# A change to a kernel

A Trainium2 kernel in raw Bass. Each change is traced through the code before it is run; then its result is given, and at the end why.

## The inputs

From the reference program:

~~~python
D_MODEL = 1024
BATCH = 1
SEQ = 512
DEPTH = 1
GRID_W = 64
HEAD_DIM = 64
ATTN_HEADS = 8
ATTN_KV_HEADS = 2
ATTN_GROUP = ATTN_HEADS // ATTN_KV_HEADS
ROPE_THETA = 10000.0
Q_BLOCK = 128
HGRN_HEADS = 8
HGRN_KEY_DIM = 64
HGRN_VAL_DIM = 64
HGRN_CHUNK = 32
ATTN_WIDTH = ATTN_HEADS * HEAD_DIM
KV_WIDTH = ATTN_KV_HEADS * HEAD_DIM
HGRN_KW = HGRN_HEADS * HGRN_KEY_DIM
HGRN_VW = HGRN_HEADS * HGRN_VAL_DIM
D_FF = 2816
NORM_EPS = 1e-6
IN_SPLITS = (ATTN_WIDTH, KV_WIDTH, KV_WIDTH, HGRN_KW, HGRN_KW, HGRN_KW, HGRN_VW, HGRN_VW, D_MODEL, D_MODEL)
IN_WIDTH = 3 * KV_WIDTH + ATTN_WIDTH - KV_WIDTH + 3 * HGRN_KW + 2 * HGRN_VW + 2 * D_MODEL
kernel_name = "hybrid_gqa_axial_hgrn2_macaron"
_drawn_inputs = setup_inputs
def setup_inputs(seed: int = 0) -> dict:
    key = jax.random.key(seed)
    ks = jax.random.split(key, 20)
    f32 = jnp.float32
    def w(k, shape, fan_in):
        return jax.random.normal(k, shape, f32) * (fan_in ** -0.5)
    def gain(k, shape):
        return 1.0 + 0.02 * jax.random.normal(k, shape, f32)
    return {
        "x": jax.random.normal(ks[0], (BATCH, SEQ, D_MODEL), f32),
        "ffn1_norm_g": gain(ks[1], (DEPTH, D_MODEL)),
        "ffn1_w_gate": w(ks[2], (DEPTH, D_MODEL, D_FF), D_MODEL),
        "ffn1_w_up": w(ks[3], (DEPTH, D_MODEL, D_FF), D_MODEL),
        "ffn1_w_down": w(ks[4], (DEPTH, D_FF, D_MODEL), D_FF),
        "mix_norm_g": gain(ks[5], (DEPTH, D_MODEL)),
        "w_in": w(ks[6], (DEPTH, D_MODEL, IN_WIDTH), D_MODEL),
        "q_norm_g": gain(ks[7], (DEPTH, HEAD_DIM)),
        "k_norm_g": gain(ks[8], (DEPTH, HEAD_DIM)),
        "hgrn_lb_logits": 0.1 * jax.random.normal(ks[9], (2, DEPTH + 1, HGRN_KW), f32),
        "hgrn_out_norm_g": gain(ks[10], (DEPTH, HGRN_VW)),
        "w_branch_attn": w(ks[11], (DEPTH, ATTN_WIDTH, D_MODEL), ATTN_WIDTH),
        "w_branch_hgrn": w(ks[12], (DEPTH, HGRN_VW, D_MODEL), HGRN_VW),
        "w_out": w(ks[13], (DEPTH, D_MODEL, D_MODEL), D_MODEL),
        "ffn2_norm_g": gain(ks[14], (DEPTH, D_MODEL)),
        "ffn2_w_gate": w(ks[15], (DEPTH, D_MODEL, D_FF), D_MODEL),
        "ffn2_w_up": w(ks[16], (DEPTH, D_MODEL, D_FF), D_MODEL),
        "ffn2_w_down": w(ks[17], (DEPTH, D_FF, D_MODEL), D_FF),
        "final_norm_g": gain(ks[18], (D_MODEL,)),
    }
def setup_inputs(seed=0):
    import zlib
    import numpy as np
    out = dict(_drawn_inputs(seed))
    spreads = {}
    factors = {'ffn1_norm_g': 5.869,
     'mix_norm_g': 5.759,
     'q_norm_g': 8.0,
     'k_norm_g': 8.0,
     'hgrn_lb_logits': 8.0,
     'hgrn_out_norm_g': 8.0,
     'ffn2_norm_g': 7.548,
     'final_norm_g': 2.91}
    for name, (base, spread) in spreads.items():
        noise = np.random.default_rng([zlib.crc32(name.encode()), seed]).standard_normal(out[name].shape)
        drawn = base * np.exp(spread * noise) if base else spread * noise
        out[name] = __import__('jax').numpy.asarray(drawn.astype(out[name].dtype))
    for name, factor in factors.items():
        out[name] = (out[name] * factor).astype(out[name].dtype)
    return out
~~~

## The kernel

This version passes the check below. Parts that the changes do not touch are left out, as marked.

~~~python
from contextlib import ExitStack
import numpy as np
import concourse.bass as bass
from concourse import mybir
F32 = mybir.dt.float32
F32R = mybir.dt.float32r
I32 = mybir.dt.int32
U32 = mybir.dt.uint32
ALU = mybir.AluOpType
ACT = mybir.ActivationFunctionType
AX = mybir.AxisListType
P = 128
D, S, FF = 1024, 512, 2816
HD = 64
NH, NKV = 8, 2
HH = 8
CHUNK = 32
SUPER = 2 * CHUNK
NSUP = S // SUPER
EPS = 1e-6
ROOT_D = D ** -0.5
KT = D // P
FT = FF // P
ST = S // P
# ... lines 25 to 27 left out
PAIRS = HH // 2
# ... lines 29 to 40 left out
V_TILES = {i: w for w, i in enumerate(i for i, (kind, _) in enumerate(PROJ) if kind in ("av", "hi"))}
# ... lines 42 to 46 left out
TILES = 2 * PAIRS
SCRATCH = 2048
ITEMS = 4 * ST
MIX_CONSTS = [("cos", S), ("sin", S), ("keep", S), ("mask", 2 * P), ("head_mean", P)]
MIX_COLS = sum(w for _, w in MIX_CONSTS)
def build(nc, xT_in, up1, down1, proj, gates, branch, wout, up2, down2, mix_const, small_const, gains, gain_row, lb_logits, x_spill, out):
    with ExitStack() as ctx:
        def sb(name, shape, dt=F32):
            return ctx.enter_context(nc.sbuf_tensor(name, shape, dt))
        def sem(name):
            return ctx.enter_context(nc.semaphore(name))
        small = sb("small", [P, 2 * P])
        ones, ident = small[:, 0:P], small[:, P:2 * P]
        gain = sb("gain", [P, 40])
        fac = sb("fac", [P, 2, NSUP, 2])
        gq8 = sb("gq8", [P, 1])
        lbl = sb("lbl", [P, 2, HH])
        lb, one_minus_lb, lb_minus_one = (sb(n, [P, HH]) for n in ("lb", "one_minus_lb", "lb_minus_one"))
        lbt = sb("lbt", [P, 2, HH])
        neg_max, prob_sum = sb("neg_max", [P, ITEMS, 2]), sb("prob_sum", [P, ITEMS, 2])
        inv_sum = sb("inv_sum", [P, ITEMS, 2])
        tok_sum = sb("tok_sum", [P, ST, 2])
        tok_b, tok_v, tok_y, tok_t = (sb(n, [P, ST]) for n in ("tok_b", "tok_v", "tok_y", "tok_t"))
# ... lines 70 to 75 stand in the diff
        w_hi, w_lo = sb("w_hi", [P, W_SLOTS, DW], F32R), sb("w_lo", [P, W_SLOTS, DW], F32R)
        rs = sb("rs", [P, S])
        sq_sum = sb("sq_sum", [P, S])
        sq = sb("sq", [P, S])
        REGION = 110 * 1024
        region_at = nc.sbuf_base
        sb("region", [P, REGION // 4])
        assert big_at % LINE == 0 and region_at % LINE == 0
        ffn_words = 2 * FT * S
        def at(name, kib, shape, dt=F32):
            n = 4 * int(np.prod(shape[1:]))
            assert kib * 1024 + n <= REGION, name
            return nc.alloc_sbuf_tensor_at(name, shape, dt, offset=region_at + int(kib * 1024))
        assert ffn_words * 4 <= 88 * 1024
        g_hi, g_lo = at("g_hi", 0, [P, FT, S], F32R), at("g_lo", 44, [P, FT, S], F32R)
        rs_t = at("rs_t", 94, [P, S])
        gn, sg, un = at("gn", 88, [P, S]), at("sg", 90, [P, S]), at("un", 92, [P, S])
        x_tok = at("x_tok", 94, [P, ST, D])
        out_gain = xT[:, 0:2, :].rearrange("p a b -> p (a b)")
        forget = at("forget", 0, [P, HH, S])
        yb = at("yb", 0, [P, 2 * PAIRS, S], F32R)
        ya_hi, ya_lo = at("ya_hi", 16, [P, 4, S], F32R), at("ya_lo", 24, [P, 4, S], F32R)
        hq, hgate = at("hq", 32, [P, 4, S]), at("hgate", 40, [P, 4, S])
        v_h = at("v_h", 48, [P, ST, S])
        consts = at("consts", 56, [P, MIX_COLS])
        c = {}
        col = 0
        for name, width in MIX_CONSTS:
            c[name] = consts[:, col:col + width]
            col += width
# ... lines 106 to 112 stand in the diff
        q_sq, q_ms, q_rs, q_t = (at(n, 87 + 2 * i, [P, S]) for i, n in enumerate(("q_sq", "q_ms", "q_rs", "q_t")))
        silu_tmp = [q_sq, q_ms, q_rs, q_t]
        k_in = [at("k_in0", 64, [P, S]), sq_sum]
        b_cum = [at("b_cum0", 66, [P, S]), at("b_cum1", 68, [P, S])]
        q_pad = [at("q_pad0", 78, [P, 7, S])[:, 0:7:6, :], xT[:, 6:8, :]]
        k_sc = [at("k_sc0", 70, [P, S]), at("k_sc1", 72, [P, S])]
        q_sc, k_end = at("q_sc", 74, [P, S]), at("k_end", 76, [P, S])
        k_nat = [at("k_nat0", 80, [P, ST, P]), at("k_nat1", 88, [P, ST, P])]
        kq_far = at("kq_far", 82, [P, NSUP, 2, CHUNK])
        state = [at("state0", 84, [P, HD, NSUP]), at("state1", 86, [P, HD, NSUP])]
        sc_m = [at("sc_m0", 96, [P, 2, S]), at("sc_m1", 100, [P, 2, S])]
        decay = [at("decay0", 104, [P, S])[:], at("decay1", 106, [P, S])[:]]
        spare = at("spare", 108, [P, 1, S])
        o_ms, o_rs = at("o_ms", 92, [P, S]), at("o_rs", 94, [P, S])
        o_t = at("o_t", 56, [P, S])
        o_u = at("o_u", 58, [P, S])
        m_hi, m_lo = at("m_hi", 66, [P, KT, S], F32R), at("m_lo", 48, [P, KT, S], F32R)
        places = {"x": xT, "hq": hq, "hgate": hgate, "spare": spare, "k_in0": k_in[0][:].unsqueeze(1),
                  "k_in1": k_in[1][:].unsqueeze(1)}
        gate_at = [places[name][:, n, :] for name, n in GATE_PLACES]
        ps = ctx.enter_context(nc.psum_tensor("ps", [P, 8, S], F32))
        UP_BANKS, RES_BANKS, MEAN_BANK, Y_BANKS = (0, 2), 4, 6, (6, 7)
        XT_BANKS, TOK_BANKS = (4, 5, 7), (4, 0)
# ... lines 136 to 140 left out
        hh_done, h_done, mean_done = sem("hh_done"), sem("h_done"), sem("mean_done")
# ... lines 142 to 152 left out
        s_done, nm_done, p_done, pt_done = sem("s_done"), sem("nm_done"), sem("p_done"), sem("pt_done")
        pta_done, ptb_done, pv_done = sem("pta_done"), sem("ptb_done"), sem("pv_done")
# ... lines 155 to 157 left out
        d1_done, d3_done = sem("d1_done"), sem("d3_done")
        fd_done, fac_done, kfar_done, qfar_done = sem("fd_done"), sem("fac_done"), sem("kfar_done"), sem("qfar_done")
        e5_done = sem("e5_done")
        e1_done, e2_done, e3_done, e4_done = sem("e1_done"), sem("e2_done"), sem("e3_done"), sem("e4_done")
# ... lines 162 to 165 left out
        ocp_done, pad_zeroed = sem("ocp_done"), sem("pad_zeroed")
# ... lines 167 to 169 left out
        spilled, x_back, sgate_done = sem("spilled"), sem("x_back"), sem("sgate_done")
# ... lines 171 to 180 left out
        head_rows = (slice(0, HD), slice(HD, P))
# ... lines 182 to 184 left out
        def _(sp):
            def x_part(n):
                sp.dma_start(xT[:, n, :], xT_in[:, n, :]).then_inc(x_loaded[n], 16)
            def weight_part(i, h):
                part = slice(PART * h, PART * (h + 1))
# ... lines 190 to 225 left out
            for t in range(ST):
                if t < ST - 1:
# ... lines 228 to 231 left out
            sp.wait_ge(out_stored, 16 * 2 * ST)
        @block.gpsimd
        def _(pool):
# ... lines 235 to 256 left out
            def to_end(u):
# ... lines 258 to 262 left out
                nc.gpsimd.tensor_tensor(fac[:, u % 2, :, :], upper, lower, ALU.subtract).then_inc(fd_done, 1)
                if u == 0:
                    pool.wait_ge(pt_done, 2 * ITEMS)
                else:
                    pool.wait_ge(kt_done, u)
                end = b3[:, :, 0 if u % 2 else SUPER - 1]
                nc.gpsimd.tensor_tensor(supers(k_end[:]), end.unsqueeze(2).to_broadcast([P, NSUP, SUPER]), b3,
                                        ALU.subtract).then_inc(d3_done, 1)
            def query(u):
                pool.wait_ge(e1_done, u + 1)
                pool.wait_ge(sil_done, u // 2 + 1)
                nc.gpsimd.tensor_tensor(q_sc[:], q_sc[:], hq[:, u // 2, :], ALU.mult).then_inc(qs_done, 1)
                pool.wait_ge(qs_done, u + 1)
                pool.wait_ge(fac_done, u + 1)
                late = 1 - u % 2
                nc.gpsimd.tensor_tensor(kq_far[:, :, late, :], supers(q_sc[:])[:, :, CHUNK * late:CHUNK * (late + 1)],
                                        fac[:, u % 2, :, late].unsqueeze(2).to_broadcast([P, NSUP, CHUNK]), ALU.mult).then_inc(qfar_done, 1)
            def key_to_end(u):
                pool.wait_ge(e3_done, u + 1)
                pool.wait_ge(k_done, u + 1)
                nc.gpsimd.tensor_tensor(k_end[:], k_end[:], k_in[u % 2][:], ALU.mult).then_inc(ke_done, 1)
            def gate_outputs(t):
# ... lines 285 to 292 stand in the diff
            to_end(0)
# ... lines 294 to 302 stand in the diff
                key_to_end(u + 1)
                if u and u % 2 == 0:
                    gate_outputs(u // 2 - 1)
                if u + 2 < TILES:
                    to_end(u + 2)
            gate_outputs(PAIRS - 1)
            pool.wait_ge(mean_done, 2)
            for n in range(KT):
                accumulate(n == 0, 16 + n)
            pool.wait_ge(grow_loaded, 16)
            for t in range(ST):
                pool.wait_ge(tsq_done, t + 1)
                nc.gpsimd.tensor_tensor(x_tok[:, t, 0:S], x_tok[:, t, 0:S], out_gain[:, 0:S], ALU.mult).then_inc(tgain_done, 1)
        @block.scalar
        def _(act):
            A = nc.scalar.activation
            for i in range(FIRST_UNITS):
                act.dma_start(raw[:, i, 0:PART], up1[i, :, 0:PART]).then_inc(part_loaded[0][i], 16)
            nc.scalar.preload_act_table_set("natural_log_exp_and_others")
            act.dma_start(xT[:, 1, :], xT_in[:, 1, :]).then_inc(x_loaded[1], 16)
            act.dma_start(raw[:, 0, PART:2 * PART], up1[0, :, PART:2 * PART]).then_inc(part_loaded[1][0], 16)
# ... lines 324 to 326 left out
            def split_hi(cst, it=0, width=None):
# ... lines 328 to 333 left out
                A(w_hi[:, cst % 4, 0:width], raw[:, cst % 2, 0:width], ACT.Copy).then_inc(hi_done, 1)
            def x_tile(r, it, q, split):
# ... lines 336 to 340 left out
                if split:
                    A(h_hi[:, n, :], xT[:, n, :], ACT.Copy,
                      scale=gain[:, bass.ds(8 * r + n, 1)]).then_inc(hh_done, 1)
            def x_to_tokens(groups):
                for g in groups:
                    act.wait_ge(xt_done, g + 1)
                    A(x_tok[:, g // 2, S * (g % 2):S * (g % 2 + 1)], ps[:, XT_BANKS[g % 3], :], ACT.Copy).then_inc(xtok_done, 1)
            def down_tokens():
# ... lines 349 to 352 left out
                for t in range(ST):
                    act.wait_ge(res_done, t + 1)
                    A(xT[:, 2 + t, :], x_tok[:, t, 0:S], ACT.Square, scale=ROOT_D, accum_out=tok_sum[:, t, 0:1]).then_inc(tsq_done, 1)
                    for u in range(FT // 2 + 3 * t, min(FT, FT // 2 + 3 * t + 3)):
                        split_hi(base + u + AHEAD)
                for t in range(ST):
                    act.wait_ge(res_done, ST + t + 1)
                    A((xT[:, 6, :], xT[:, 7, :], sq[:], sq_sum[:])[t], x_tok[:, t, S:D], ACT.Square, scale=ROOT_D,
# ... lines 361 to 363 left out
                    act.wait_ge(tsq_done, ST + t + 1)
                    A(tok_y[:, t:t + 1], tok_sum[:, t, 1:2], ACT.Ln, bias=tok_b[:, t:t + 1]).then_inc(tln_done, 1)
                    act.wait_ge(tln_done, t + 1)
                    A(tok_y[:, t:t + 1], tok_y[:, t:t + 1], ACT.Exp, scale=-0.5).then_inc(ty_done, 1)
                    act.wait_ge(trs_done, t + 1)
                    act.wait_ge(tgain_done, t + 1)
                    A(x_tok[:, t, 0:S], x_tok[:, t, 0:S], ACT.Copy, scale=tok_y[:, t:t + 1]).then_inc(out_act, 1)
                act.wait_ge(out_act, ST)
                act.dma_start(out[ST - 1, :, 0:S], x_tok[:, ST - 1, 0:S]).then_inc(out_stored, 16)
            def rms_estimate(m):
                act.wait_ge(mean_done, m + 1)
                A(sq[:], ps[:, MEAN_BANK, :], ACT.Copy, scale=1.0 / D, bias=EPS).then_inc(rv_done, 1)
# ... lines 376 to 378 left out
                A(rs[:], rs[:], ACT.Exp, scale=-0.5).then_inc(ry_done, 1)
            def ffn(k):
                base, f0 = BASE[f"up{k}"], FT * (k - 1)
                def up_body(it, first=False, groups=()):
                    for q in range(2):
# ... lines 384 to 394 left out
                        A(g_hi[:, 2 * it + q, :], un[:], ACT.Copy).then_inc(ghi_done, 1)
# ... lines 396 to 417 left out
                with act.Fori(0, KT // 2 - 1) as it:
                    down_body(it)
                down_body(KT // 2 - 1)
            def first_parts(h):
                part = slice(PART * h, PART * (h + 1))
                for i in range(FIRST_UNITS):
                    act.wait_ge(raw_loaded[i] if h == PARTS - 1 else part_loaded[h][i], 16)
                    A(w_hi[:, i, part], raw[:, i, part], ACT.Copy).then_inc(first_hi, 1)
            first_parts(0)
            act.wait_ge(const_loaded, 16)
            for n in range(KT):
                act.wait_ge(x_loaded[n], 16)
                A(h_hi[:, n, :], xT[:, n, :], ACT.Copy, scale=gain[:, n:n + 1]).then_inc(hh_done, 1)
                if n in PART_BEHIND:
                    first_parts(PART_BEHIND.index(n) + 1)
            for n in range(KT):
                if n >= 3:
                    act.wait_ge(sum_done, n - 1)
                A((sq, un)[n % 2][:] if n else sq_sum[:], xT[:, n, :], ACT.Square).then_inc(sq_done, 1)
                if n == 2:
                    split_hi(2)
# ... lines 439 to 447 stand in the diff
                    if q:
                        act.wait_ge(pt_done, 2 * q - 1 + a)
                    A(prob[:, a, :], ps[:, 2 + a, :], ACT.Exp, bias=neg_max[:, q, a:a + 1],
                      accum_out=prob_sum[:, q, a:a + 1]).then_inc(p_done, 1)
            def normalize_probs(q):
                act.wait_ge(inv_done, q + 1)
# ... lines 454 to 460 stand in the diff
                for j in range(HH):
                    A(forget[:, j, :], forget[:, j, :], ACT.Sigmoid).then_inc(fs_done, 1)
                    if j >= 4:
                        act.wait_ge(sil_done, j - 3)
                    A(silu_tmp[j % 4][:], (hq, hgate)[j // 4][:, j % 4, :], ACT.Sigmoid).then_inc(sl_done, 1)
                nc.scalar.preload_act_table_set("natural_log_exp_and_others")
            act.dma_start(consts[:], mix_const).then_inc(mix_loaded, 16)
            act.wait_ge(h_done, 16)
            act.dma_start(x_spill, xT[:]).then_inc(spilled, 16)
            nc.scalar.preload_act_table_set("natural_log_exp_and_others")
            base = BASE["proj"]
            for i, (kind, t) in enumerate(PROJ):
                if i == 2:
                    act.wait_ge(lb_ready, 1)
                    A(lbt[:], lbt[:], ACT.Exp).then_inc(lb_exp, 1)
                if 3 <= i <= 7:
                    m = i - 3
                    act.wait_ge(qms_done, m + 1)
                    if m:
                        act.wait_ge(qn_done, m)
                    A(q_ms[:], ps[:, 4, :], ACT.Copy, bias=EPS).then_inc(qeps_done, 1)
# ... lines 482 to 484 left out
                    A(q_rs[:], q_rs[:], ACT.Exp, scale=-0.5).then_inc(qr_done, 1)
                if 0 <= i - FIRST_ITEM - 1 < ITEMS:
# ... lines 487 to 498 left out
                if w is not None:
                    act.wait_ge(vt_done, w + 1)
                    vt = ps[:, 7, :].rearrange("p (a b) -> p a b", b=P)
                    A(v_a[:] if w == 0 else v_h[:, :, P * (w - 1):P * w], vt, ACT.Copy).then_inc(vn_done, 1)
                q = i - FIRST_ITEM
                if q >= 6 and q % 4 == 2:
                    y_hi(q // 4 - 1)
                if q >= 1:
                    prob_t_copy(q - 1)
                if 0 <= q < ITEMS:
                    exp_scores(q)
            gate_base = BASE["gates"]
            def log_f(u):
                if u >= 2:
                    act.wait_ge(ks_done, u - 1)
                    act.wait_ge(ke_done, u - 1)
                else:
                    act.wait_ge(s_done, 2 * ITEMS)
                act.wait_ge(fs_done, u + 1)
                A(k_in[u % 2][:], forget[:, u, :], ACT.Identity, bias=one_minus_lb[:, u:u + 1],
                  scale=lb_minus_one[:, u:u + 1]).then_inc(k_done, 1)
                A(forget[:, u, :], forget[:, u, :], ACT.Ln, bias=lb[:, u:u + 1], scale=one_minus_lb[:, u:u + 1]).then_inc(lf_done, 1)
# ... lines 521 to 544 stand in the diff
                act.wait_ge(oms_done, t + 1)
                A(o_ms[:], ps[:, 6, :], ACT.Copy, bias=EPS).then_inc(oeps_done, 1)
                act.wait_ge(oeps_done, t + 1)
                A(o_rs[:], o_ms[:], ACT.Ln).then_inc(act_seq, 1)
                act.wait_ge(act_seq, 5 + t + 1)
                A(o_rs[:], o_rs[:], ACT.Exp, scale=-0.5).then_inc(or_done, 1)
                act.wait_ge(or_done, t + 1)
                A(o_u[:], o_rs[:], ACT.Square).then_inc(oy_done, 1)
            def yb_hi(t):
                act.wait_ge(on_done, t + 1)
                A(yb[:, 2 * t, :], o_u[:], ACT.Copy).then_inc(ybhi_done, 1)
            def keys_to_sbuf(u):
                act.wait_ge(kt_done, u + 1)
                if u:
                    act.wait_ge(con_done, u)
                else:
                    act.wait_ge(zero_done, 6)
                for b, tokens in enumerate(head_rows):
                    A(k_nat[b][tokens, :, :].rearrange("p j c -> p (j c)"), ps[tokens, 6, :], ACT.Copy).then_inc(kn_done, 1)
            def outputs_to_sbuf(t):
                act.wait_ge(o_done, 2 * t + 2)
                if t:
                    act.wait_ge(on_done, t)
                for a, rows in enumerate(head_rows):
                    out = o_t[rows, :].rearrange("p (j b c) -> p j b c", b=2, c=P)
                    for b, from_rows in enumerate(head_rows):
                        A(out[:, :, b, :], ps[from_rows, 7, 2 * P * a:2 * P * (a + 1)].rearrange("p (j c) -> p j c", c=P),
                          ACT.Copy).then_inc(ocp_done, 1)
# ... lines 573 to 604 left out
            norm_exp(PAIRS - 1)
            yb_hi(PAIRS - 1)
            split_hi(gate_base + GATES_LAST[1] + AHEAD)
            base = BASE["branch"]
            for n in range(KT):
# ... lines 610 to 615 left out
                A(m_hi[:, n, :], gate_at[2 * n], ACT.Copy).then_inc(mhi_done, 1)
                if n == 4:
                    act.wait_ge(mlo_done, 4)
                    act.wait_ge(spilled, 16)
# ... lines 620 to 631 left out
        def _(dve):
            V = nc.vector
            seq = [0]
            def link(ins):
                seq[0] += 1
                ins.then_inc(dve_seq, 1)
                dve.wait_ge(dve_seq, seq[0])
            def tt(out, a, b, op):
                return V.tensor_tensor(out, a, b, op)
            def stt(out, a, s, b, op0, op1):
                return V.scalar_tensor_tensor(out, a, s, b, op0, op1)
# ... lines 643 to 669 left out
            def token_residual(t, half):
                out = x_tok[:, t, S * half:S * (half + 1)]
                stt(out, ps[:, TOK_BANKS[half] + t, :], 0.5, out, ALU.mult, ALU.add).then_inc(res_done, 1)
            def down_tokens():
# ... lines 674 to 676 left out
                dve.wait_ge(xtok_done, 2 * ST)
                dve.wait_ge(unit_done, base + half_units + W_CREDIT)
                for t in range(ST):
# ... lines 680 to 683 left out
                dve.wait_ge(tsq_done, ST)
                V.tensor_scalar(tok_b[:], tok_sum[:, :, 0], EPS, None, ALU.add).then_inc(tv_done, 1)
# ... lines 686 to 689 left out
                for t in range(ST):
                    col = slice(t, t + 1)
# ... lines 692 to 695 left out
                    dve.wait_ge(tsq_done, ST + t + 1)
                    link(V.tensor_scalar(tok_v[:, col], tok_sum[:, t, 1:2], tok_b[:, col], -0.5, ALU.add, ALU.mult))
# ... lines 698 to 700 left out
                finish(ST - 1)
# ... lines 702 to 745 left out
            def first_parts(h):
                part = slice(PART * h, PART * (h + 1))
# ... lines 748 to 750 left out
            def first_sum(n):
                dve.wait_ge(sq_done, n + 1)
                dve.wait_ge(sum_done, n)
                tt(sq_sum[:], sq_sum[:], (sq, un)[n % 2][:], ALU.add).then_inc(sum_done, 1)
            first_parts(0)
            for n in range(KT):
                h_tile(0, 0, n)
                if n in PART_BEHIND:
                    first_parts(PART_BEHIND.index(n) + 1)
            dve.wait_ge(sq_done, 1)
            dve.sem_inc(sum_done, 1)
            first_sum(1)
            split_lo(2)
            for n in range(2, KT):
                first_sum(n)
            ffn(1)
            def y_lo(t):
                dve.wait_ge(yahi_done, t + 1)
                tt(ya_lo[:, t, :], ps[:, Y_BANKS[t % 2], :], ya_hi[:, t, :].bitcast(F32), ALU.subtract).then_inc(yalo_done, 1)
            def inverse_sums(q):
                dve.wait_ge(p_done, 2 * q + 2)
                V.reciprocal(inv_sum[:, q, :], prob_sum[:, q, :]).then_inc(inv_done, 1)
# ... lines 773 to 779 stand in the diff
                        V.reduce_max(neg_max[:, q, a:a + 1], ps[:, 2 + a, :], AX.X, negate=True).then_inc(nm_done, 1)
            def lower_bound():
                dve.wait_ge(lb_loaded, 16)
                link(tt(lb[:], lbl[:, 0, :], lbl[:, 1, :], ALU.max))
                tt(lbt[:, 0, :], lbl[:, 0, :], lb[:], ALU.subtract)
                tt(lbt[:, 1, :], lbl[:, 1, :], lb[:], ALU.subtract).then_inc(lb_ready, 1)
                V.tensor_scalar(gq8[:], gain[:, 32:33], HD ** -0.5, None, ALU.mult)
                dve.wait_ge(lb_exp, 1)
                link(tt(lb[:], lbt[:, 0, :], lbt[:, 1, :], ALU.add))
                link(V.reciprocal(lb[:], lb[:]))
                link(tt(lb[:], lb[:], lbt[:, 0, :], ALU.mult))
                link(V.tensor_scalar(one_minus_lb[:], lb[:], -1.0, 1.0, ALU.mult, ALU.add))
                link(V.tensor_scalar(lb_minus_one[:], lb[:], -1.0, None, ALU.add))
            def silu(j):
                dve.wait_ge(sl_done, j + 1)
                if j < 4:
                    tt(hq[:, j, :], hq[:, j, :], silu_tmp[j][:], ALU.mult).then_inc(sil_done, 1)
                else:
                    stt(hgate[:, j - 4, :], hgate[:, j - 4, :], gain[:, 30 + j:31 + j], silu_tmp[j - 4][:],
                        ALU.mult, ALU.mult).then_inc(sil_done, 1)
            base = BASE["proj"]
            for i, (kind, t) in enumerate(PROJ):
# ... lines 802 to 810 left out
                if 0 <= i - FIRST_ITEM - 1 < ITEMS:
# ... lines 812 to 838 left out
            def gate_evac(g):
                if g == 0:
                    dve.wait_ge(spilled, 16)
# ... lines 842 to 845 left out
            def cumulate(u):
                b, turn = b_cum[u % 2], slice(None, None, -1 if u % 2 else 1)
                dve.wait_ge(lf_done, u + 1)
                V.tensor_tensor_scan(b[:, turn], c["keep"], forget[:, u, turn], 0.0, ALU.mult, ALU.add).then_inc(b_done, 1)
                dve.wait_ge(b_done, u + 1)
                b3 = chunks(b[:])
                mid = b3[:, :, CHUNK // 2 if u % 2 else CHUNK // 2 - 1]
                tt(chunks(k_sc[u % 2][:]), b3, mid.unsqueeze(2).to_broadcast([P, 2 * NSUP, CHUNK]), ALU.subtract).then_inc(d1_done, 1)
            def normalize(t):
                dve.wait_ge(oy_done, t + 1)
                link(stt(o_u[:], o_u[:], -0.5, o_ms[:], ALU.mult, ALU.mult))
                link(stt(o_rs[:], o_u[:], 1.5, o_rs[:], ALU.add, ALU.mult))
                dve.wait_ge(og_done, t + 1)
                tt(o_u[:], o_t[:], o_rs[:], ALU.mult).then_inc(on_done, 1)
                dve.wait_ge(on_done, t + 1)
            def yb_lo(t):
                dve.wait_ge(ybhi_done, t + 1)
                tt(yb[:, 2 * t + 1, :], o_u[:], yb[:, 2 * t, :].bitcast(F32), ALU.subtract).then_inc(yblo_done, 1)
                dve.wait_ge(yblo_done, t + 1)
            def query_key(u):
                par = u % 2
                dve.wait_ge(e2_done, u + 1)
                dve.wait_ge(k_done, u + 1)
                tt(k_sc[par][:], k_sc[par][:], k_in[par][:], ALU.mult).then_inc(ks_done, 1)
                dve.wait_ge(ks_done, u + 1)
                dve.wait_ge(fac_done, u + 1)
                tt(kq_far[:, :, par, :], supers(k_sc[par][:])[:, :, CHUNK * par:CHUNK * (par + 1)],
# ... lines 873 to 880 stand in the diff
                    tt(q_pad[u % 2][rows, a, :], b_cum[u % 2][rows, :], hq[rows, u // 2, :], ALU.mult).then_inc(qe_done, 1)
            def mask_scores(u):
                dve.wait_ge(sc_done, u + 1)
                if u >= 2:
                    dve.wait_ge(o_done, u - 1)
                d = u % 2
                V.copy_predicated(sc_m[d][:].rearrange("p a (j b) -> p (a j) b", b=P),
                                  c["mask"][:, P * d:P * (d + 1)].bitcast(U32).unsqueeze(1).to_broadcast([P, 2 * ST, P]),
                                  ps[:, 2:4, :].rearrange("p a (j b) -> p (a j) b", b=P)).then_inc(scm_done, 1)
            def scan_states(u):
                dve.wait_ge(con_done, u + 1)
                dve.wait_ge(e5_done, u + 1)
                if u >= 2:
                    dve.wait_ge(o_done, u - 1)
                turn = slice(None, None, -1 if u % 2 else 1)
                con, flat = ps[:, 4 + u % 2, :], state[u % 2][:].rearrange("p e n -> p (e n)")
                V.tensor_tensor_scan(flat[:, turn], decay[u % 2][:, turn], con[:, turn], 0.0, ALU.mult, ALU.add).then_inc(state_done, 1)
            g0, g1 = GATES_ATTN
            dve.wait_ge(s_done, 2 * ITEMS)
            gate_evac(g0)
            for j in range(HH):
# ... lines 902 to 940 left out
            normalize(PAIRS - 1)
            yb_lo(PAIRS - 1)
# ... lines 943 to 967 left out
        def _(pe):
            T = nc.tensor
            def product(bank, slot, tiles, moving_hi, moving_lo, first_wait=None, start=True, stop=True, off=0):
                for j in range(tiles):
                    if first_wait:
                        first_wait(j)
                    cols = slice(P * (off + j), P * (off + j + 1))
                    T.matmul(ps[:, bank, :], w_hi[:, slot, cols], moving_hi(j), start=start and j == 0, stop=False)
                    T.matmul(ps[:, bank, :], w_hi[:, slot, cols], moving_lo(j), start=False, stop=False)
                    ins = T.matmul(ps[:, bank, :], w_lo[:, slot, cols], moving_hi(j), start=False,
                                   stop=stop and j == tiles - 1)
                return ins
# ... lines 980 to 983 left out
            def mean(m):
# ... lines 985 to 987 left out
                T.matmul(ps[:, MEAN_BANK, :], ones, sq_sum[:], start=True, stop=True).then_inc(mean_done, 1)
            def x_transposes(g):
                t, half = g // 2, g % 2
                if g >= 3:
                    pe.wait_ge(xtok_done, g - 2)
                for i in range(4):
                    ins = T.transpose(ps[:, XT_BANKS[g % 3], P * i:P * (i + 1)], xT[:, 4 * half + i, P * t:P * (t + 1)], ident)
                ins.then_inc(xt_done, 1)
            def token_products(t, half, slot, kp, last=False):
                rows = slice(P * t, P * (t + 1))
                for i in range(2):
                    j, bank = 2 * kp + i, TOK_BANKS[half] + t
                    cols = slice(S * i, S * (i + 1))
                    first, end = kp == 0 and i == 0, kp == FT // 2 - 1 and i == 1
                    T.matmul(ps[:, bank, :], g_hi[:, j, rows], w_hi[:, slot, cols], start=first, stop=False)
                    T.matmul(ps[:, bank, :], g_lo[:, j, rows], w_hi[:, slot, cols], start=False, stop=False)
                    ins = T.matmul(ps[:, bank, :], g_hi[:, j, rows], w_lo[:, slot, cols], start=False, stop=end)
                return ins
            def down_tokens():
                base, half_units = BASE["down2"], FT // 2
                pe.wait_ge(xtok_done, 2 * ST)
                for half in range(2):
                    if half:
                        pe.wait_ge(gate_read, 2 * FT + BANK_CREDIT)
                        pe.wait_ge(up_read, 2 * FT + BANK_CREDIT)
                    for kp in range(half_units - (2 if half else 0)):
                        cst = base + half_units * half + kp
                        pe.wait_ge(lo_done, cst + 1 + RAW_CREDIT)
                        if half == 0:
                            pe.wait_ge(glo_done, FT + 2 * kp + 2)
                        for t in range(ST):
                            ins = token_products(t, half, cst % 4, kp)
                        ins.then_inc(unit_done, 1)
                cst = base + FT - 2
                pe.wait_ge(lo_done, cst + 2 + RAW_CREDIT)
                for t in range(ST):
                    token_products(t, 1, cst % 4, half_units - 2)
                    token_products(t, 1, (cst + 1) % 4, half_units - 1).then_inc(tok_done, 1)
            def first_pair():
                banks = UP_BANKS
                for j in range(KT):
                    cols = slice(P * j, P * (j + 1))
                    h, new = j // (KT // PARTS), j % (KT // PARTS) == 0
                    pe.wait_ge(hh_done, j + 1)
                    for i, bank in enumerate(banks):
                        if new:
                            pe.wait_ge(first_hi, FIRST_UNITS * h + i + 1)
                        T.matmul(ps[:, bank, :], w_hi[:, i, cols], h_hi[:, j, :], start=j == 0, stop=False)
                    pe.wait_ge(h_done, j + 1)
                    for i, bank in enumerate(banks):
                        T.matmul(ps[:, bank, :], w_hi[:, i, cols], h_lo[:, j, :], start=False, stop=False)
                    for i, bank in enumerate(banks):
                        if new:
                            pe.wait_ge(first_lo, FIRST_UNITS * h + i + 1)
                        ins = T.matmul(ps[:, bank, :], w_lo[:, i, cols], h_hi[:, j, :], start=False, stop=j == KT - 1)
                        if j == KT - 1:
                            ins.then_inc(unit_done, 1)
# ... lines 1045 to 1074 left out
                            cst = base + 2 * q + w
                            pe.wait_ge(lo_done, cst + 4 * it + 1 + RAW_CREDIT)
                            wait = (lambda j: pe.wait_ge(glo_done, f0 + FT // 2 * w + j + 1)) if first and q == 0 else None
                            product(RES_BANKS + q, cst % 4, FT // 2, lambda j: g_hi[:, FT // 2 * w + j, :],
                                    lambda j: g_lo[:, FT // 2 * w + j, :], wait, start=w == 0, stop=w == 1).then_inc(unit_done, 1)
                down_body(0, True)
                with pe.Fori(1, KT // 2) as it:
                    down_body(it)
            pe.wait_ge(warm_ready, 1)
            for _ in range(WARM):
                T.matmul(ps[:, WARM_BANK, :], g_lo[:, 0, 0:P], g_lo[:, 0, :], start=True, stop=True)
            ffn(1)
            base = BASE["proj"]
            def scores(q):
                t, qt = q // 4, q % 4
                if q == 0:
                    pe.wait_ge(rope_done, 5)
                for a in range(2):
                    if q:
                        pe.wait_ge(p_done, 2 * q - 1 + a)
                    rows = slice(HD * a, HD * (a + 1))
# ... lines 1096 to 1127 stand in the diff
                    scores(q)
            for i, (kind, t) in enumerate(PROJ):
                cst = base + i
                pe.wait_ge(lo_done, cst + 1 + RAW_CREDIT)
                pe.wait_ge(proj_read, i + 1)
                h_unit(i % 2, cst, h_wait(1) if i == 0 else None).then_inc(unit_done, 1)
                if i == 0:
                    mean(1)
                if i == 1:
                    pe.wait_ge(mix_loaded, 16)
                w = V_TILES.get(i - 1)
                if w is not None:
                    pe.wait_ge(proj_read, i + BANK_CREDIT)
                    if w:
                        pe.wait_ge(vn_done, w)
                    for j in range(ST):
                        ins = T.transpose(ps[:, 7, P * j:P * (j + 1)], v_tmp[:, P * j:P * (j + 1)], ident)
                    ins.then_inc(vt_done, 1)
                if 2 <= i <= 6:
                    m = i - 2
                    pe.wait_ge(qsq_done, m + 1)
                    if m:
                        pe.wait_ge(qeps_done, m)
                    T.matmul(ps[:, 4, :], c["head_mean"], q_sq[:], start=True, stop=True).then_inc(qms_done, 1)
# ... lines 1152 to 1166 left out
            for q, g in zip(range(len(PROJ) - FIRST_ITEM, ITEMS + 3), GATES_ATTN):
# ... lines 1168 to 1171 left out
            def mean_square(t):
                pe.wait_ge(osq_done, t + 1)
                pe.wait_ge(kn_done, 2 * min(2 * t + 3, TILES))
                T.matmul(ps[:, 6, :], c["head_mean"], o_ms[:], start=True, stop=True).then_inc(oms_done, 1)
            def key_transposes(u):
# ... lines 1177 to 1181 left out
                for j in range(ST):
                    ins = T.transpose(ps[:, 6, P * j:P * (j + 1)], k_end[:, P * j:P * (j + 1)], ident)
                ins.then_inc(kt_done, 1)
            def chunk_scores(u):
# ... lines 1186 to 1189 left out
                for j in range(ST):
                    cols = slice(P * j, P * (j + 1))
                    for a, rows in enumerate(head_rows):
                        T.matmul(ps[:, 2 + a, cols], k_sc[u % 2][rows, cols], q_sc[rows, cols], start=True, stop=True)
# ... lines 1194 to 1196 left out
                for n in range(NSUP):
                    s0 = SUPER * (n % 2) + CHUNK * early
                    cols = slice(SUPER * n + CHUNK * late, SUPER * n + CHUNK * (late + 1))
                    for a, rows in enumerate(head_rows):
                        ins = T.matmul(ps[s0:s0 + CHUNK, 2 + a, cols], kq_far[rows, n, early, :], kq_far[rows, n, late, :],
                                       start=True, stop=True)
                ins.then_inc(sc_done, 1)
            def contributions(u):
# ... lines 1205 to 1209 left out
                for n in range(NSUP):
                    j = n // 2
                    for a, rows in enumerate(head_rows):
                        h = u // 2 * 2 + a
                        ins = T.matmul(ps[rows, 4 + u % 2, :].rearrange("p (e n) -> p e n", n=NSUP)[:, :, n],
                                       k_nat[n % 2][:, j, HD * a:HD * (a + 1)], v_h[:, j, HD * h:HD * (h + 1)], start=True, stop=True)
                ins.then_inc(con_done, 1)
            def outputs(u):
# ... lines 1218 to 1223 left out
                for j0 in (0, 2):
                    for a in range(2):
                        h = 2 * t + a
                        for b, rows in enumerate(head_rows):
                            T.matmul(ps[rows, 7, 2 * P * a + HD * j0:2 * P * a + HD * j0 + P], v_h[:, j0 + b, HD * h:HD * (h + 1)],
                                     sc_m[d][:, a, P * (j0 + b):P * (j0 + b + 1)], start=d == 0 and j0 == 0 and a == 0, stop=False)
                    for i in range(2):
                        for b, rows in enumerate(head_rows):
# ... lines 1232 to 1234 left out
                            out = ps[rows, 7, :].rearrange("p (a j c) -> p a j c", a=2, c=SUPER)[:, :, j0 + i, :]
                            ins = T.matmul(out, state[d][:, :, n + 1 if d else n - 1], q_pad[d][:, :, SUPER * n:SUPER * (n + 1)],
                                           start=False, stop=d == 1 and n >= NSUP - 3)
                ins.then_inc(o_done, 1)
# ... lines 1239 to 1253 left out
            mean_square(PAIRS - 1)
# ... lines 1255 to 1278 left out
def kernel(**inputs):
# ... lines 1280 to 1297 left out
    at, start = {}, 0
    for name, width in (("aq", NH * HD), ("ak", P), ("av", P), ("hq", S), ("ff", S), ("fb", S), ("hi", S), ("hg", S),
                        ("ga", D), ("gb", D)):
        at[name] = start
        start += width
    head = np.arange(HD)
    def cols(kind, t):
        if kind == "aq":
            return at["aq"] + np.concatenate([HD * t + head, HD * (t + 4) + head])
        if kind == "hf":
            return at[("ff", "fb")[t % 2]] + block(t // 2)
        return at[kind] + block(t)
    w_in = a["w_in"][0]
    proj = square_units(w_in, [cols(kind, t) for kind, t in PROJ])
    pair_rows = np.concatenate([np.concatenate([HD * t + head, HD * (t + 4) + head]) for t in range(4)])
# ... lines 1313 to 1317 left out
    def column_tiles(v):
        return v.reshape(-1, P).T
# ... lines 1320 to 1323 left out
    lb = a["hgrn_lb_logits"].reshape(2, 2, PAIRS, 2, HD).transpose(3, 4, 1, 2, 0).reshape(P, 2, HH)
    grid_w, n_freq = 64, HD // 4
# ... lines 1326 to 1329 left out
    cos = np.cos(ang).astype(np.float32)[:, p % 32].T
    sin = np.sin(ang).astype(np.float32)[:, p % 32].T * np.where(p % HD < 32, -1.0, 1.0)[:, None]
# ... lines 1332 to 1334 left out
    head_mean = (p[:, None] // HD == p[None] // HD) / HD
    consts = np.concatenate([cos, sin, keep, mask, head_mean], axis=1).astype(np.float32)
    xT = a["x"][0].reshape(S, KT, P).transpose(2, 1, 0)
# ... lines 1338 to 1345 left out
    out = nc.dram_tensor("out_dram", (ST, P, D), F32, kind="ExternalOutput").ap()
# ... lines 1347 to 1350 left out
~~~

## The check

Each version is built for the chip and then run in the instruction-level simulator with its race detector on. The run must end, and the outputs must be finite and agree with the reference within bounds. A version can fail by a data race, a semaphore race, a deadlock, NaN or inf, wrong values, a read of memory that it has not written, or a refusal by the build. The simulator fills memory that was never written with NaN and refuses most reads of bytes that still belong to an earlier tile.

## Change 1, to the kernel above

~~~diff
--- before.py
+++ after.py
@@ -70,6 +70,7 @@
         pad_at = -(-nc.sbuf_base // 32) * 32
         big_at = -(-(pad_at + 32) // LINE) * LINE
         sb("to_line", [P, (big_at - pad_at) // 4])
+        assert nc.sbuf_base == big_at
         xT = sb("xT", [P, KT, S])
         h_hi, h_lo = sb("h_hi", [P, KT, S], F32R), sb("h_lo", [P, KT, S], F32R)
         raw = sb("raw", [P, RAW_SLOTS, DW])
@@ -106,7 +107,9 @@
         qk = at("qk", 64, [P, 5, S])
         v_a = at("v_a", 74, [P, ST, P])
         prob = at("prob", 76, [P, 2, S])
-        prob_t = at("prob_t", 80, [P, 2, ST, P])
+        prob_t0 = nc.alloc_sbuf_tensor_at("prob_t0", [P, ST, 4, P], F32, offset=big_at + 2 * 4 * S)
+        prob_t1 = [nc.alloc_sbuf_tensor_at("prob_t1a", [P, ST // 2, 4, P], F32, offset=big_at + 6 * 4 * S),
+                   at("prob_t1b", 56, [P, ST // 2, 4, P])]
         q_cos = prob
         q_swap = [at("q_swap0", 16, [P, S]), at("q_swap1", 18, [P, S])]
         v_tmp = at("v_tmp", 85, [P, S])
@@ -285,8 +288,6 @@
                 pool.wait_ge(osq_done, t + 1)
                 pool.wait_ge(sil_done, HH)
                 nc.gpsimd.tensor_tensor(o_t[:], o_t[:], hgate[:, t, :], ALU.mult).then_inc(og_done, 1)
-            pool.wait_ge(spilled, 16)
-            nc.gpsimd.memset(q_pad[1], 0.0).then_inc(pad_zeroed, 1)
             pool.wait_ge(sil_done, HH)
             pool.wait_ge(pt_done, 2 * ITEMS)
             nc.gpsimd.memset(q_pad[0], 0.0).then_inc(pad_zeroed, 1)
@@ -294,9 +295,11 @@
             query(0)
             key_to_end(0)
             pool.wait_ge(sil_done, HH)
-            pool.wait_ge(pv_done, ITEMS)
+            pool.wait_ge(pv_done, PAIRS)
             for masked in k_nat:
                 nc.gpsimd.memset(masked[:], 0.0).then_inc(zero_done, 1)
+            pool.wait_ge(spilled, 16)
+            nc.gpsimd.memset(q_pad[1], 0.0).then_inc(pad_zeroed, 1)
             to_end(1)
             for u in range(TILES - 1):
                 query(u + 1)
@@ -439,9 +442,9 @@
             ffn(1)
             def prob_t_copy(q):
                 act.wait_ge(pt_done, 2 * q + 1)
-                if q:
-                    act.wait_ge(pv_done, q)
-                A(prob_t[:, 0, :, :].rearrange("p a b -> p (a b)"), ps[:, 4, :], ACT.Copy).then_inc(pta_done, 1)
+                if q >= 4 and q % 4 == 0:
+                    act.wait_ge(pv_done, q // 4)
+                A(prob_t0[:, :, q % 4, :], ps[:, 4, :].rearrange("p (j c) -> p j c", c=P), ACT.Copy).then_inc(pta_done, 1)
             def exp_scores(q):
                 for a in range(2):
                     act.wait_ge(nm_done, 2 * q + 1 + a)
@@ -454,7 +457,7 @@
                 for a in range(2):
                     A(prob[:, a, :], prob[:, a, :], ACT.Copy, scale=inv_sum[:, q, a:a + 1]).then_inc(pn_done, 1)
             def y_hi(t):
-                act.wait_ge(pv_done, 4 * t + 4)
+                act.wait_ge(pv_done, t + 1)
                 A(ya_hi[:, t, :], ps[:, Y_BANKS[t % 2], :], ACT.Copy).then_inc(yahi_done, 1)
             def sigmoids():
                 act.wait_ge(proj_read, len(PROJ) + BANK_CREDIT)
@@ -521,24 +524,24 @@
             def exponentials(u):
                 act.wait_ge(d1_done, u + 1)
                 if u == 0:
-                    act.wait_ge(pv_done, ITEMS)
+                    act.wait_ge(pv_done, PAIRS)
                     act.wait_ge(zero_done, 4)
                 if u:
                     act.wait_ge(sc_done, u)
                 b, first, end = b_cum[u % 2], (1, 0)[u % 2], (SUPER - 1, 0)[u % 2]
                 A(q_sc[:], k_sc[u % 2][:], ACT.Exp).then_inc(e1_done, 1)
+                act.wait_ge(fd_done, u + 1)
+                A(fac[:, u % 2, :, :], fac[:, u % 2, :, :], ACT.Exp).then_inc(fac_done, 1)
+                act.wait_ge(e1_done, u + 1)
+                A(k_sc[u % 2][:], k_sc[u % 2][:], ACT.Exp, scale=-1.0).then_inc(e2_done, 1)
+                act.wait_ge(d3_done, u + 1)
+                A(k_end[:], k_end[:], ACT.Exp).then_inc(e3_done, 1)
                 if u >= 2:
                     act.wait_ge(state_done, u - 1)
-                act.wait_ge(fd_done, u + 1)
-                A(fac[:, u % 2, :, :], fac[:, u % 2, :, :], ACT.Exp).then_inc(fac_done, 1)
                 n = slice(first, first + NSUP - 1)
                 ends = b[:].rearrange("p (n c) -> p n c", c=SUPER)[:, n, end]
                 A(decay[u % 2].rearrange("p (e n) -> p e n", n=NSUP)[:, :, n],
                   ends.unsqueeze(1).to_broadcast([P, HD, NSUP - 1]), ACT.Exp).then_inc(e5_done, 1)
-                act.wait_ge(e1_done, u + 1)
-                A(k_sc[u % 2][:], k_sc[u % 2][:], ACT.Exp, scale=-1.0).then_inc(e2_done, 1)
-                act.wait_ge(d3_done, u + 1)
-                A(k_end[:], k_end[:], ACT.Exp).then_inc(e3_done, 1)
                 act.wait_ge(e5_done, u + 1)
                 A(b[:], b[:], ACT.Exp).then_inc(e4_done, 1)
             def norm_exp(t):
@@ -773,7 +776,9 @@
             def attention_step(q):
                 if 0 <= q - 1 < ITEMS:
                     dve.wait_ge(pt_done, 2 * q)
-                    V.tensor_copy(prob_t[:, 1, :, :].rearrange("p a b -> p (a b)"), ps[:, 5, :]).then_inc(ptb_done, 1)
+                    for half in range(2):
+                        V.tensor_copy(prob_t1[half][:, :, (q - 1) % 4, :],
+                                      ps[:, 5, S // 2 * half:S // 2 * (half + 1)].rearrange("p (j c) -> p j c", c=P)).then_inc(ptb_done, 1)
                 if 0 <= q < ITEMS:
                     for a in range(2):
                         dve.wait_ge(s_done, 2 * q + 1 + a)
@@ -873,8 +878,8 @@
                    fac[:, par, :, par].unsqueeze(2).to_broadcast([P, NSUP, CHUNK]), ALU.mult).then_inc(kfar_done, 1)
             def query_from_edge(u):
                 dve.wait_ge(e4_done, u + 1)
-                if u == 0:
-                    dve.wait_ge(pad_zeroed, 2)
+                if u < 2:
+                    dve.wait_ge(pad_zeroed, u + 1)
                 if u >= 2:
                     dve.wait_ge(o_done, u - 1)
                 for a, rows in enumerate(head_rows):
@@ -1096,32 +1101,33 @@
                     T.matmul(ps[:, 2 + a, :], qk[rows, 1 + t, P * qt:P * (qt + 1)], qk[rows, 0, :],
                              start=True, stop=True).then_inc(s_done, 1)
             def prob_transposes(q):
-                for a, ev in ((0, pta_done), (1, ptb_done)):
+                for a in range(2):
                     pe.wait_ge(pn_done, 2 * q + 1 + a)
-                    if q:
-                        pe.wait_ge(ev, q)
+                    if q and a == 0:
+                        pe.wait_ge(pta_done, q)
+                    if q and a == 1:
+                        pe.wait_ge(ptb_done, 2 * q)
                     for j in range(ST):
                         ins = T.transpose(ps[:, 4 + a, P * j:P * (j + 1)], prob[:, a, P * j:P * (j + 1)], ident)
                     ins.then_inc(pt_done, 1)
-            def weighted(q):
-                t, qt = q // 4, q % 4
-                if q == 0:
+            def weighted(t):
+                if t == 0:
                     pe.wait_ge(vn_done, 1)
-                if q == 4:
+                if t == 1:
                     pe.wait_ge(vn_done, 5)
-                if t >= 2 and qt == 0:
+                if t >= 2:
                     pe.wait_ge(yalo_done, t - 1)
-                pe.wait_ge(pta_done, q + 1)
-                pe.wait_ge(ptb_done, q + 1)
+                pe.wait_ge(pta_done, 4 * t + 4)
+                pe.wait_ge(ptb_done, 8 * t + 8)
                 for j in range(ST):
-                    for a in range(2):
-                        rows = slice(HD * a, HD * (a + 1))
-                        ins = T.matmul(ps[rows, Y_BANKS[t % 2], P * qt:P * (qt + 1)], v_a[:, j, rows], prob_t[:, a, j, :],
+                    for a, rows in enumerate(head_rows):
+                        probs = prob_t1[j // 2][:, j % 2, :, :] if a else prob_t0[:, j, :, :]
+                        ins = T.matmul(ps[rows, Y_BANKS[t % 2], :], v_a[:, j, rows], probs.rearrange("p s c -> p (s c)"),
                                        start=j == 0, stop=j == ST - 1)
                 ins.then_inc(pv_done, 1)
             def items(q):
-                if 0 <= q - 2 < ITEMS:
-                    weighted(q - 2)
+                if 0 <= q - 2 < ITEMS and q % 4 == 1:
+                    weighted((q - 2) // 4)
                 if 0 <= q - 1 < ITEMS:
                     prob_transposes(q - 1)
                 if 0 <= q < ITEMS:
~~~

### Trace

**Step 1. Hunks in order.**
- `assert nc.sbuf_base == big_at`: a check before `xT`.
- `prob_t` at region 80 goes. `prob_t0` (8192 bytes) is placed at `big_at + 4096`, `prob_t1a` (4096 bytes) at `big_at + 12288`, and `prob_t1b` (4096 bytes) at region 56.
- Pool: the `q_pad[1]` memset and its `spilled` wait move behind the `k_nat` memsets; `pv_done` is awaited at 4, not 16.
- `prob_t_copy`: writes slot `q % 4`; waits `pv_done` at q = 4, 8, 12.
- `y_hi`: `pv_done` at t + 1.
- `exponentials`: the decay block moves behind `e3_done`.
- `attention_step`: two copies, hence two `ptb_done` increments per item.
- `query_from_edge`: waits `pad_zeroed` at u + 1 for u < 2.
- PE: `prob_transposes` has new counts; `weighted(t)` runs once per four items, N = 512, banks 6 and 7; `items` calls it at q = 5, 9, 13, 17.

**Step 2. Addresses.** One row `xT[:, n, :]` is 512 × 4 = 2048 bytes. `xT` follows `to_line`, so with the new assert it starts at `big_at`. `prob_t0` therefore covers `xT[:, 2:6]` and `prob_t1a` covers `xT[:, 6:8]`, ending at 16384 bytes, exactly the end of `xT`. `prob_t1b` covers region 56 to 60 KiB. `consts` starts at 56, with `cos` 56–58, `sin` 58–60, `keep` from 60. Only `cos` and `sin` are overwritten. `sb` placements are linear and `to_line` has the computed remainder, so the assert is consistent with the printed arithmetic.

**Step 3. Are `cos` and `sin` still needed at the first write of `prob_t1b`?** DVE writes it after `dve.wait_ge(pt_done, 2 * q)`, q = 1. The transposes follow `scores(0)`, which has `pe.wait_ge(rope_done, 5)`. All five `qk` tiles are roped by then. The later tenants `o_t` and `o_u` are written on the scalar queue behind `act.wait_ge(pv_done, PAIRS)` in `exponentials(0)`. That range closes.

**Step 4. Slot reuse and counts in attention.** For items 0 to 3, `pta_done` reaches 4 and `ptb_done` 8. At q = 5, `weighted(0)` waits for exactly 4 and 8, then `prob_transposes(4)` follows. Item 4 reuses slot 0: the scalar copy waits `pv_done` 1. The DVE copy has no such wait, but waits `pt_done` 10, raised by the second transpose group of item 4, issued on PE after `weighted(0)`. The Trainium skill's TensorE page says matmuls start and complete in program order, so those reads are finished. For item 12, `weighted(2)` at q = 13 needs 12 and 24, which are present. The last trip, q = 17, needs 16 and 32, met by items up to 15. In `prob_transposes`, `ptb_done` 2·q means both halves of the preceding item have left bank 5.

Could this circle wait on itself? `prob_t_copy(4)` needs `weighted(0)`, which needs copies only up to item 3. No cycle there.

**Step 5. Y banks and operands.** The two heads write rows 0–63 and 64–127, different quadrants, each with `start=j == 0`, so one clear does not touch the other's bits. A row of 512 fp32 fills one bank. Bank 7 is guarded against the V transposes by `vn_done` 5, and reuse for t = 2 and 3 by `yalo_done` 1 and 2. `y_hi(0)` at q = 6 waits `pv_done` 1. The merged view `"p s c -> p (s c)"` is dense: the four slots adjoin. Indices match: slot `q % 4` lands in the former column block `qt`, and key block j selects `v_a[:, j, rows]`. Values are right.

**Step 6. Who else holds `xT[:, 2:8]` when the first copies write?** The scalar queue does:
`act.wait_ge(h_done, 16)`
`act.dma_start(x_spill, xT[:]).then_inc(spilled, 16)`
This DMA reads all of `xT`, rows 2 to 7 included. The instruction only issues the transfer; completion is known when `spilled` is 16. Afterwards the same queue reaches `prob_t_copy(0)` at i = `FIRST_ITEM` + 1. Its only waits are `pt_done` 1 and, for q of 4 or more, `pv_done`. It then writes `prob_t0`, the bytes of `xT[:, 2:6]`.

Does any chain carry the spill's completion into `pt_done`? The printed chain is `pn_done`, `p_done`, `s_done`, `rope_done`, `proj_read`, `lo_done`. `mix_loaded`, awaited by PE at i == 1, belongs to the other DMA on that queue, the constants. A DMA issued earlier on one queue gives no completion order for a later one: the Trainium skill's DMA page says the ordering available is the completion semaphore.

**Step 7. Where is `spilled` awaited?** The printed places are the pool wait, now behind `pv_done` 4; `gate_evac` at g == 0, behind `dve.wait_ge(s_done, 2 * ITEMS)`; and the scalar wait at `n == 4` in the branch loop. All come after the first copies. Formerly nothing in attention wrote `xT`: the old `prob_t` was at region 80. DVE is in the same position: `attention_step(1)` waits only `pt_done` 2 and then writes `prob_t1a` over `xT[:, 6:8]`. Lines 487–498 and 802–838 are left out; the later explicit waits on the same two engines would be redundant if those held one. On the printed lines, a DMA read and two engine writes of the same bytes are unordered.

**Step 8. Moved pool memset.** `q_pad[1]` is `xT[:, 6:8]`, also `prob_t1a`; its memset now follows `pv_done` 4, hence the last `weighted`. `pad_zeroed` 1 is `q_pad[0]`, 2 is `q_pad[1]`, and u = 0 and 1 wait for just those. `to_end(1)` is behind the memset, and `spilled` depends on nothing there. Closed.

**Step 9. Reordered `exponentials`.** `state_done` u − 1 still precedes the decay write; `e4` still follows `d3_done`, `fd_done` and `e5_done`, so `b` is overwritten only after its readers. Moving the state wait later only loosens the queue.

**Step 10. Gate evacuation.** `gate_evac(g0)` may write a row of `xT` while `weighted(3)` reads. `GATE_PLACES` and the evacuation lines are left out, so this stays undecided.

**Step 11. Weighing.** Counts, slots, banks and values hold. The missing order is between the spill's read of `xT` and the first writes of `prob_t0` and `prob_t1a`. Timing may let the DMA land first, leaving values intact, but no wait establishes it, and the race detector should report it. The forecast is a data race, met at the first probability copies; the remaining doubt is an unprinted wait.

Verdict before the run: it fails with a data race (chance of passing: 24 in 100).

### Result

The version failed with a data race.

~~~text
RaceCondition: Single-core race (core 0)
WRITE(prob_t0_67) without proper synchronization with prior op READ(xT) that updates spilled to 16, but this WRITE only waited on spilled >= 0. The prior op is SDMA packets on HWDGE queue of Activation (qActDynamicHW) engines 0,1,2,3,4,5,6,7,8,9,10,11,12,13,14,15 (#6 on engine 0).
Prior Instruction I-889 : ACT DMACopy wait:S[h_done]>=16 out=[dt.float32@x_spill_dram_set:[[4096, 128], [1, 4096]]] in=[dt.float32@xT_set:[[4096, 128], [1, 4096]]] queue=qActDynamicHW mode=Copy oob_is_err=True cce_op=AluOpType.bypass single_packet=False ant_dge_precooked=True  update:S[spilled]+=16
Current Instruction I-998 : ACT Activation wait:S[pt_done]>=1 out=[dt.float32@prob_t0_67_set:[[2048, 128], [512, 4], [1, 128]]] in=[dt.float32@ps_set+2048:[[4096, 128], [1, 512]], 0, 1, 0] func=ActivationFunctionType.Copy  update:S[pta_done]++1
~~~

## Trying a fix

Step 6 found this fault: I-889 is the `x_spill` DMA raising `spilled` to 16, and I-998 is `prob_t_copy(0)`, which waited on `spilled` >= 0. The same slip stands in `attention_step(1)` for `prob_t1a`. Each engine needs `spilled` 16 before its first copy.

~~~diff
--- before.py
+++ after.py
@@ -442,4 +442,6 @@
             ffn(1)
             def prob_t_copy(q):
+                if q == 0:
+                    act.wait_ge(spilled, 16)
                 act.wait_ge(pt_done, 2 * q + 1)
                 if q >= 4 and q % 4 == 0:
@@ -776,4 +778,6 @@
             def attention_step(q):
                 if 0 <= q - 1 < ITEMS:
+                    if q == 1:
+                        dve.wait_ge(spilled, 16)
                     dve.wait_ge(pt_done, 2 * q)
                     for half in range(2):
~~~

Both writers of the former `xT` rows now wait for the full count of the only printed DMA that raises `spilled`. That DMA waits only for `h_done` 16, reached before it is issued, so no circle forms. No memory is added. The remaining risk is a hidden fault: an early gate evacuation into rows 2 to 7 during `weighted(3)`, or one in the reordered `exponentials`. The placement from row 2 on makes the first unlikely. Chance of passing: 76 in 100.

The patched version passed the check.

The run confirms that the patched version passes; it was not run on a chip. The patch cures the fault and keeps the new placement, giving up the overlap of each engine's first copy with the spill. The vector wait was not tested alone. One wait on PE before `prob_transposes(0)` would also order both engines. The forecast's "makes the first unlikely" is a guess, since `GATE_PLACES` is left out.

## Why change 1 failed

The rule comes from the Trainium skill's DMA page: the full count of the completion semaphore orders a DMA before a later engine instruction that overwrites its bytes, and the issuing queue does not. In the kernel before, `prob_t` lay at region 80, and the pool memset of `q_pad[1]` had its own spill wait. A chip is exposed too: a slow spill would save probabilities as residual rows. How often that would happen was not run.

The trace in hindsight. The trace's forecast was right. Step 6 decided it, and step 7 found the vector engine's like exposure on the printed lines, which the repair also closes. No message names the vector write, and the left-out lines 802 to 838 could hold a wait.

Step 7 has one false sentence: "Formerly nothing in attention wrote `xT`". The earlier pool code ran `nc.gpsimd.memset(q_pad[1], 0.0)`, on `xT[:, 6:8]`, behind the spill but ahead of its wait for `pt_done` 2 * `ITEMS`, so it could fall inside attention.

The message settles the doubt of steps 6 and 7 over left-out scalar lines: none held the wait. The patched version's pass brought no report for step 10's `gate_evac` doubt, which rested on left-out lines.

To carry over. When a buffer is moved onto a tensor that an earlier DMA reads, check that each engine's first write to it is ordered behind a wait for that DMA's full completion count, its own or one that its waits lead back to, even on the engine that issued the DMA.
